# A change to a kernel

A Trainium2 kernel in raw Bass. Each change is traced through the code before it is run; then its result is given, and at the end why.

## The inputs

From the reference program:

~~~python
D_MODEL = 1024
BATCH = 1
SEQ = 256
DEPTH = 2
DEC_BATCH = 1
DEC_SEQ = 256
PAST_LEN = 128
N_EVEN = (DEPTH + 1) // 2
N_ODD = DEPTH // 2
ALPHA = (2.0 * DEPTH) ** 0.25
BETA = (8.0 * DEPTH) ** -0.25
LN_EPS = 1e-5
D_FF = 2816
CONV_W = 4
CONV_PAD_LEFT = 2
ML_WIDTH = D_MODEL
ML_HEADS = 4
ML_DH = ML_WIDTH // ML_HEADS
ML_QKV_BLOCK = 4
ML_NBLK = ML_WIDTH // ML_QKV_BLOCK
ML_CHUNK = 128
LRU_WIDTH = D_MODEL
LRU_BLOCKS = 16
LRU_BDIM = LRU_WIDTH // LRU_BLOCKS
LRU_C = 8.0
HG_HEADS = 8
HG_DH = 128
HG_WIDTH = HG_HEADS * HG_DH
HG_CHUNK = 16
RET_HEADS = 4
RET_DK = 256
RET_DV = 256
RET_QK_WIDTH = RET_HEADS * RET_DK
RET_WIDTH = RET_HEADS * RET_DV
RET_CHUNK = 128
ROPE_BASE = 10000.0
EVEN_SIZES = [ML_WIDTH, ML_WIDTH, LRU_WIDTH, LRU_WIDTH]
ODD_SIZES = [HG_WIDTH] * 5 + [RET_QK_WIDTH, RET_QK_WIDTH, RET_WIDTH, RET_WIDTH]
EVEN_IN = sum(EVEN_SIZES)
ODD_IN = sum(ODD_SIZES)
kernel_name = 'hybrid_bidir_mlstm_rglru_hgrn2_retnet_encoder'
~~~

The reference program's inputs, by name, type and shape:

~~~text
x_prompt: float32 [1, 256, 1024]
x_sample: float32 [1, 256, 1024]
ffn_a_w_in: float32 [2, 1024, 5632]
ffn_a_w_out: float32 [2, 2816, 1024]
ffn_b_w_in: float32 [2, 1024, 5632]
ffn_b_w_out: float32 [2, 2816, 1024]
ln_g: float32 [2, 3, 1024]
ln_b: float32 [2, 3, 1024]
ev_w_in: float32 [1, 1024, 4096]
ev_w_out: float32 [1, 2048, 1024]
ml_conv_w: float32 [1, 4, 1024]
ml_conv_b: float32 [1, 1024]
ml_wq: float32 [1, 256, 4, 4]
ml_wk: float32 [1, 256, 4, 4]
ml_wv: float32 [1, 256, 4, 4]
ml_w_ig: float32 [1, 2, 3072, 4]
ml_b_ig: float32 [1, 2, 4]
ml_w_fg: float32 [1, 2, 3072, 4]
ml_b_fg: float32 [1, 2, 4]
ml_norm_g: float32 [1, 1024]
lru_conv_w: float32 [1, 4, 1024]
lru_conv_b: float32 [1, 1024]
lru_w_a: float32 [1, 2, 16, 64, 64]
lru_b_a: float32 [1, 2, 1024]
lru_w_x: float32 [1, 2, 16, 64, 64]
lru_b_x: float32 [1, 2, 1024]
lru_lambda: float32 [1, 2, 1024]
od_w_in: float32 [1, 1024, 9216]
od_w_out: float32 [1, 2048, 1024]
hg_lb_logits: float32 [2, 1024]
hg_norm_g: float32 [1, 1024]
ret_norm_g: float32 [1, 1024]
~~~

## The kernel

This version passes the check below. Parts that the changes do not touch are left out, as marked.

~~~python
from contextlib import ExitStack
import concourse.bass as bass
import numpy as np
from concourse import mybir
F32 = mybir.dt.float32
F32R = mybir.dt.float32r
U8 = mybir.dt.uint8
ALU = mybir.AluOpType
ACT = mybir.ActivationFunctionType
P = 128
SEQS, L = 2, 256
T = SEQS * L
SB = L // P
NB = SEQS * SB
D = 1024
KD = D // P
# ... lines 17 to 24 left out
NH = 4
HT = 2
HG = 8
# ... lines 28 to 30 left out
SUB_POOL = (4, 5, 6, 7)
LOW_DVE = (4, 7)
# ... lines 33 to 38 stand in the diff
                  ("lb", 2 * KD), ("hg_g", KD), ("ret_g", KD)):
    VEC[_name] = sum(n for _, n in VEC.values()), _n
# ... lines 41 to 47 left out
def build(nc, a):
    off = [(nc.sbuf_base + 63) // 64 * 64]
    def at(name, shape, dt, where):
        return nc.alloc_sbuf_tensor_at(name, shape, dt, offset=where)
# ... lines 52 to 56 left out
    def sb(name, shape, dt=F32, area=off):
        t = at("sb_" + name, shape, dt, area[0])
        area[0] += size(shape, dt)
        assert area[0] <= nc.sbuf_usable_end, (name, area[0], nc.sbuf_usable_end)
        return t
    w4 = sb("w4", [P, 3, KD, 4])
# ... lines 63 to 70 left out
    con = sb("con", [P, NC - P])
    mean_r = sb("mean_r", [P, P], F32R)
# ... lines 73 to 79 stand in the diff
    gT = sb("gT", [P, 2, NB, NH])
    odd_area = [off[0]]
# ... lines 82 to 89 stand in the diff
    fa = [free]
    hh = sb("hh", [P, FT, T], F32R, fa)
    hl = sb("hl", [P, FT, T], F32R, fa)
    sg = sb("sg", [P, 2, T], F32, fa)
    hf = sb("hf", [P, 2, T], F32, fa)
    lt = at("sb_lt", [P, 4, T], F32, fa[0] - 4 * T * 4)
# ... lines 96 to 101 stand in the diff
    yB = ma[0]
    yhB = sb("yhB", [P, KD, T], F32R, ma)
    ylB = sb("ylB", [P, KD, T], F32R, ma)
    q_all = at("sb_q_all", [P, KD, T], F32, free)
    k_all = at("sb_k_all", [P, KD, T], F32, free + KD * T * 4)
    tmp = ma[0]
    va = [tmp]
    vT = sb("vT", [P, NB, D], F32, va)
    e0 = [ev_area[0] - 4 * T * 4]
    cc = sb("cc", [P, T], F32, e0)
    cv = sb("cv", [P, SEQS, L], F32, e0)
    gw = sb("gw", [P, 2, P], F32, e0)
    bd = sb("bd", [P, 3, P], F32, e0)
    assert e0[0] <= ev_area[0]
    e1 = [va[0]]
    gf = at("sb_gf", [NH, 2, T], F32, ev_area[0] - 2 * T * 4)
    th = sb("th", [P, 2, 2, T], F32, e1)
# ... lines 119 to 121 left out
    e2 = [e1[0]]
    lx = sb("lx", [P, SEQS, L], F32, e1)
# ... lines 124 to 130 stand in the diff
    rec = sb("rec", [P, 2, T], F32, e3)
    att = sb("att", [P, SEQS, SB, L], F32, e3)
# ... lines 133 to 138 left out
    gst = at("sb_gst", [P, KD, T], F32, yB + KD * T * 4)
    vst = at("sb_vst", [P, KD, NB, P], F32, yB)
# ... lines 141 to 145 left out
    KQ = sb("KQ", [P, 2, 2, T], F32, ha)
# ... lines 147 to 152 left out
    ks = sb("ks", [P, T], F32, ha)
# ... lines 154 to 181 left out
    with ExitStack() as ctx:
        ps = ctx.enter_context(nc.psum_tensor("ps", [P, 8, T], F32))
        def sem(name):
            return ctx.enter_context(nc.semaphore("s_" + name))
        const_in, odd_in, out_done = sem("const_in"), sem("odd_in"), sem("out_done")
        x_in = [[sem(f"x_in{q}_{k}") for k in range(0, KD, 2)] for q in range(SEQS)]
        raw_in, bd_in = [sem("raw_in0"), sem("raw_in1")], sem("bd_in")
        hi_done, lo_done, w_used = sem("hi_done"), sem("lo_done"), sem("w_used")
        prep_d, prep_a = sem("prep_d"), sem("prep_a")
        step_done = sem("step_done")
        y_done, mean_mm, sum_done, sq_done = sem("y_done"), sem("mean_mm"), sem("sum_done"), sem("sq_done")
        centre_in, mean_r_in = sem("centre_in"), sem("mean_r_in")
        var_mm, var_in, rstd_done = sem("var_mm"), sem("var_in"), sem("rstd_done")
        half_mm, y6_done, sq6_done = sem("half_mm"), sem("y6_done"), sem("sq6_done")
        msq_done, mean_ev, sub_done, sub_pool = sem("msq_done"), sem("mean_ev"), sem("sub_done"), sem("sub_pool")
        x_dve, x_act, xh_done, xl_pool, xl_dve = (sem(n) for n in ("x_dve", "x_act", "xh_done", "xl_pool", "xl_dve"))
        scaled = sem("scaled")
# ... lines 199 to 207 stand in the diff
            sem(n) for n in ("den_mm", "abs_done", "dmax_done", "att_done", "z_done"))
        pv_mm, hv_done, hsq_done = (sem(n) for n in ("pv_mm", "hv_done", "hsq_done"))
        hvar_mm, hvar_in, hrstd_done = sem("hvar_mm"), sem("hvar_in"), sem("hrstd_done")
        mix_done = sem("mix_done")
        lzero, lu_ev, lx_done, lg_mm, gelu_done, lt_done = (
            sem(n) for n in ("lzero", "lu_ev", "lx_done", "lg_mm", "gelu_done", "lt_done"))
        la_done, lw_done, lsq_done, lix_done = (
            sem(n) for n in ("la_done", "lw_done", "lsq_done", "lix_done"))
        a_sig, a_i, a_q, a_kq, a_g, a_vt_mm, a_vt = (
            sem(n) for n in ("a_sig", "a_i", "a_q", "a_kq", "a_g", "a_vt_mm", "a_vt"))
        a_diag_mm, a_diag, a_cp, a_lv_mm, a_up, a_pred = (
            sem(n) for n in ("a_diag_mm", "a_diag", "a_cp", "a_lv_mm", "a_up", "a_pred"))
        a_off_mm, a_off, a_pv, a_sq, a_var, a_vin, a_rstd = (
            sem(n) for n in ("a_off_mm", "a_off", "a_pv", "a_sq", "a_var", "a_vin", "a_rstd"))
        r_q, r_k, rv_ev, rg_ev, rvt_mm, rvt_ev, rqk_mm, ratt_done, rz_ev, rz_done = (
            sem(n) for n in ("r_q", "r_k", "rv_ev", "rg_ev", "rvt_mm", "rvt_ev", "rqk_mm", "ratt_done", "rz_ev",
                             "rz_done"))
        rsq_done = sem("rsq_done")
# ... lines 226 to 240 left out
        EV_F = (26, 27, 28, 29, 30, 33, 38, 39)
        EV_F_BANKS = (0, 1, 0, 1, 0, 1, 6, 0)
        LRU_BANKS, QKV_BANKS = (5, 3, 4, 7), (3, 4, 5)
# ... lines 244 to 322 left out
        def _(pool):
            pool.sem_inc(lo_done, 2)
            def lo(kt, sl):
                pool.wait_ge(hi_done, sl.n + 3)
                n = kt * P
                pool.tensor_tensor(wl[:, sl.par, 0:n], raw[:, sl.par, 0:n], wh[:, sl.par, 0:n].bitcast(F32),
                                   ALU.subtract).then_inc(lo_done, 1)
            def los(n, kt, n0, last, begun=False):
# ... lines 331 to 336 left out
                if last:
                    lo(last, Slot(n0, n // 2 - 1, 2, 2))
            def low_of_x(n, q, tiles):
                g = SEQS * n + q
                for k in tiles:
# ... lines 342 to 344 left out
                    pool.tensor_tensor(xl[:, k, part(q)], x[:, k, part(q)], xh[:, k, part(q)].bitcast(F32),
                                       ALU.subtract).then_inc(xl_pool, 1)
            def centre(ln):
                pool.wait_ge(mean_ev, ln + 1)
                pool.wait_ge(sq_done, KD * ln + KD - 1)
                for k in SUB_POOL:
                    pool.tensor_tensor(x[:, k, part(0)], x[:, k, part(0)], lt[:, 1, part(0)],
                                       ALU.subtract).then_inc(sub_pool, 1)
            for q in range(SEQS):
                lo(KD, Slot(0, 0, 2, q))
# ... lines 355 to 361 stand in the diff
                if kind == "ffn":
                    los(IN_SLOTS, KD, n0, KH, begun=True)
# ... lines 364 to 378 left out
        def _(pe):
            pe.sem_inc(w_used, 2)
            def proj_late(bank, kt, sl, rh, rl, between=()):
                pe.wait_ge(hi_done, sl.n + 3)
                out = ps[:, bank, :]
                for k in range(kt):
                    w_h = wh[:, sl.par, k * P:k * P + P]
                    pe.matmul(out, w_h, rh(k), start=k == 0, stop=False)
                    pe.matmul(out, w_h, rl(k), start=False, stop=False)
                    if k in between:
                        between[k]()
                pe.wait_ge(lo_done, sl.n + 3)
                for k in range(kt):
                    mm = pe.matmul(out, wl[:, sl.par, k * P:k * P + P], rh(k), start=False, stop=k == kt - 1)
                mm.then_inc(w_used, 1)
            def proj(bank, kt, sl, rh, rl, start=True, stop=True, ks=None):
                first, end = ks or (0, kt)
                if first == 0:
                    pe.wait_ge(hi_done, sl.n + 3)
                    pe.wait_ge(lo_done, sl.n + 3)
                out = ps[:, bank, :]
                for k in range(first, end):
                    w_h, w_l = (w[:, sl.par, k * P:k * P + P] for w in (wh, wl))
                    pe.matmul(out, w_h, rh(k), start=start and k == 0, stop=False)
                    pe.matmul(out, w_l, rh(k), start=False, stop=False)
                    mm = pe.matmul(out, w_h, rl(k), start=False, stop=stop and k == kt - 1)
                if end == kt:
                    mm.then_inc(w_used, 1)
# ... lines 407 to 414 left out
            def pair(banks, sls, n, rest=None):
# ... lines 416 to 461 left out
                for k in range(KD - 2, KD):
                    low_in(1, k)
                    mm = mul(0, 1, wh, xl, k, stop=k == KD - 1)
                mm.then_inc(w_used, 1)
                for k in range(KD):
                    mul(1, 1, wl, xh, k)
                    mm = mul(1, 1, wh, xl, k, stop=k == KD - 1)
# ... lines 469 to 480 left out
            def out_phase(ln, n0, kt, parts, second_half=None):
# ... lines 482 to 515 left out
                def half_of(b, q, first, end):
# ... lines 517 to 521 left out
                    for k in range(first, end):
# ... lines 523 to 526 left out
                        mm = pe.matmul(out, w_h, y_l, start=False, stop=k == kt - 1)
                    return mm
                def late_half(kh, between):
# ... lines 530 to 537 left out
                    for k in range(kt):
                        if k == kt - 4:
                            between()
                        mm = pe.matmul(out, wl[:, sl.par, k * P:k * P + P], rh(False)(k)[:, part(0)], start=False,
                                       stop=k == kt - 1)
                    return mm
                def half(q, kh, first, end):
                    sl, (rh, rl) = Slot(n0, last, 2 * per, per + kh), parts[kh]
                    out = ps[:, 5 - q, part(q)]
                    for k in range(first, end):
# ... lines 548 to 551 left out
                        mm = pe.matmul(out, w_h, y_l, start=False, stop=kh == per - 1 and k == kt - 1)
# ... lines 553 to 609 left out
            def even(n0, st, rest):
                def sl(j):
                    return Slot(n0, 0, 2, j)
                def lru_gates(t):
                    pe.wait_ge(lx_done, t + 1)
                    pe.wait_ge(bd_in, 32 * (t + 1))
                    for g, bank in enumerate(LRU_BANKS):
                        if t >= 1:
                            if g < 3:
                                pe.wait_ge((vt_ev, q_ev, k_ev)[g], t)
                            else:
                                pe.wait_ge(lt_done, 4 * t)
                        pe.matmul(ps[:, bank, :], lbd[:, g, :], lx[:].rearrange("p s t -> p (s t)"),
                                  start=True, stop=True).then_inc(lg_mm, 1)
                def inner(t):
                    bq, bk, bv = QKV_BANKS
                    u = um[:, :, 2:2 + L]
# ... lines 627 to 638 stand in the diff
                                       start=True, stop=True)
                    mm.then_inc(vt_mm, 1)
# ... lines 641 to 661 left out
                def keys_queries(h):
                    for q in range(SEQS):
                        for sb_ in range(SB):
                            for z in range(HT):
                                o = q * L + sb_ * P
                                mm = pe.matmul(ps[:, 6 + q, sb_ * L:(sb_ + 1) * L], k_all[:, HT * h + z, o:o + P],
                                               q_all[:, HT * h + z, q * L:(q + 1) * L],
                                               start=z == 0, stop=z == HT - 1)
                    mm.then_inc(qk_mm, 1)
                pe.wait_ge(rows_a, 7)
# ... lines 672 to 674 left out
                pe.wait_ge(g_done, 1)
                for d in range(2):
                    for b in range(NB):
                        o = (d * NB + b) * NH
                        mm = pe.transpose(ps[:, 4, o:o + NH], gi[:, d, b * P:(b + 1) * P], ident[0:NH, 0:NH])
                mm.then_inc(gT_mm, 1)
                def early_out(f, ks=None):
                    def y_b(k):
# ... lines 683 to 705 stand in the diff
                    elif h == 1:
                        pe.wait_ge(part_in, 2)
# ... lines 708 to 714 left out
                    for d, E in enumerate((Ef, Eb)):
                        pe.wait_ge(s_done, 2 * h + d + 1)
                        for q in range(SEQS):
                            pe.matmul(ps[:, 2 + d, q * L:(q + 1) * L], cn("ones"), E[:, q, 0:L], start=True, stop=False)
                            o = q * L + (P if d == 0 else 0)
# ... lines 720 to 725 stand in the diff
                        early_out(4)
                    elif h == 2:
# ... lines 728 to 746 left out
                    for z in range(HT):
                        for q in range(SEQS):
                            for sb_ in range(SB):
                                o = (HT * h + z) * P
                                mm = pe.matmul(ps[:, 2 + z, q * L:(q + 1) * L], vT[:, q * SB + sb_, o:o + P],
                                               att[:, q, sb_, :], start=sb_ == 0, stop=sb_ == SB - 1)
                    mm.then_inc(pv_mm, 1)
# ... lines 754 to 765 left out
            def odd(n0, st, rest):
                def sl(j):
                    return Slot(n0, 0, 2, j)
# ... lines 769 to 772 left out
                def turn_i(h):
                    pe.wait_ge(a_i, h + 1)
                    for b_ in range(NB):
                        mm = pe.transpose(ps[:, 3, b_ * P:(b_ + 1) * P], hi_[:, b_ * P:(b_ + 1) * P], ident)
# ... lines 777 to 781 left out
                def mix(h):
                    last = h == HG - 1
# ... lines 784 to 789 left out
                    def turn_v():
                        pe.wait_ge(rv_ev, h + 1)
                        for b_ in range(NB):
                            mm = pe.transpose(ps[:, 4, b_ * P:(b_ + 1) * P], rv[:, b_ * P:(b_ + 1) * P], ident)
# ... lines 794 to 801 left out
                    for b_ in range(NB):
                        c = slice(b_ * P, (b_ + 1) * P)
                        mm = pe.matmul(ps[:, 5, c], ks[:, c], hq[:, c], start=True, stop=True)
                    mm.then_inc(a_diag_mm, 1)
                    for l in range(LEVELS):
# ... lines 807 to 813 left out
                        for b_ in range(NB):
                            c = slice(b_ * P, (b_ + 1) * P)
                            mm = pe.matmul(ps[:, 6 - l % 2, c], KQ[:, l % 2, 0, c], KQ[:, l % 2, 1, c],
# ... lines 817 to 879 left out
                def scores(r, bank):
                    for q in range(SEQS):
                        for sb_ in range(SB):
                            for z in range(HT):
                                o = q * L + sb_ * P
                                mm = pe.matmul(ps[:, bank + q, sb_ * L:(sb_ + 1) * L], rk[:, r % 2, z, o:o + P],
                                               rq[:, r % 2, z, q * L:(q + 1) * L], start=z == 0, stop=z == HT - 1)
                    mm.then_inc(rqk_mm, 1)
                def values(r, bank):
                    pe.wait_ge(ratt_done, r + 1)
                    for z in range(HT):
                        for q in range(SEQS):
                            for sb_ in range(SB):
                                mm = pe.matmul(ps[:, bank + z, q * L:(q + 1) * L], vst[:, HT * r + z, q * SB + sb_, :],
# ... lines 894 to 940 left out
            for st, (kind, n0, fi) in enumerate(stages):
                if kind == "ffn":
                    ffn_in(fi, n0, st, rest)
                    if st == 0:
                        pe.wait_ge(const_in, 16 * 8)
                        pe.wait_ge(mean_r_in, 1)
# ... lines 947 to 951 left out
                else:
# ... lines 953 to 955 left out
                    def y(fresh):
                        def tile(k):
                            if fresh and k in (0, KD - HT):
                                pe.wait_ge(mix_done, mixed - (k == 0))
# ... lines 960 to 970 left out
        def _(act):
            def split(kt, sl):
                act.wait_ge(raw_in[sl.par], 16 * (sl.half + 1))
                act.wait_ge(w_used, sl.n + 1)
                act.activation(wh[:, sl.par, 0:kt * P], raw[:, sl.par, 0:kt * P], ACT.Copy).then_inc(hi_done, 1)
            def ln_and_exp():
                act.preload_act_table_set("natural_log_exp_and_others")
            def used(sl):
                act.wait_ge(w_used, sl.n + 3)
# ... lines 980 to 986 stand in the diff
                act.activation(sp[:, 1, :], sp[:, 1, :], ACT.Exp, scale=-1.0).then_inc(prep_a, 1)
                act.wait_ge(prep_a, 2)
                act.activation(sp[:, 1, :], sp[:, 1, :], ACT.Ln, bias=1.0).then_inc(prep_a, 1)
                act.wait_ge(prep_d, 1)
                act.activation(lb[:, 0:2, :], lb[:, 0:2, :], ACT.Exp).then_inc(prep_a, 1)
            def ffn(fi, n0, nxt, ln):
                def tile(i, b, after, begun=False):
                    if not begun:
                        split(KD, Slot(n0, i, 4, 2 * b + 1))
                    split(after, Slot(n0, i, 4, 2 * b + 2))
# ... lines 997 to 1009 left out
            def out_splits(n0, kt, ln, n=OUT_SLOTS, begun=1):
                for j in range(begun, 5):
                    split(kt, Slot(n0, 0, 2, j))
                    if j == n // KD + 1:
                        act.wait_ge(y_done, YN * ln + 3)
                        act.activation(xh[:, 0, :], x[:, 0, :], ACT.Copy).then_inc(centre_in, 1)
# ... lines 1016 to 1019 left out
            def layer_norm(ln, kind):
# ... lines 1021 to 1024 left out
                def last(q):
# ... lines 1026 to 1078 left out
            def even(n0):
                def sl(j):
                    return Slot(n0, 0, 2, j)
# ... lines 1082 to 1088 left out
                def decay_root(t):
                    act.wait_ge(lw_done, 2 * t + 2)
                    act.activation(th[:, 0, :, :], th[:, 0, :, :], ACT.Sqrt, scale=0.25).then_inc(lsq_done, 1)
                def gelu(t):
                    used(sl(ev_g(t)))
                    if t >= 1:
                        act.wait_ge(mix_done, t)
                    act.activation(lgl[:], ps[:, 2, :], ACT.Gelu_apprx_tanh).then_inc(gelu_done, 1)
                def decay(t):
                    act.wait_ge(lt_done, 4 * t + 2)
                    for d in range(2):
                        act.activation(la[:, d, :], th[:, 0, d, :], ACT.Exp,
                                       scale=sp[:, 1, d * KD + t:d * KD + t + 1],
                                       bias=sp[:, 1, d * KD + t:d * KD + t + 1]).then_inc(la_done, 1)
                    act.wait_ge(la_done, 2 * t + 2)
                    for d in range(2):
                        act.activation(th[:, 0, d, :], th[:, 0, d, :], ACT.Tanh,
                                       scale=sp[:, 2, d * KD + t:d * KD + t + 1],
                                       bias=sp[:, 2, d * KD + t:d * KD + t + 1]).then_inc(lw_done, 1)
                def lru_in(t):
# ... lines 1109 to 1113 left out
                    act.activation(lum[:, :, 2:2 + L], seqs(ps[:, 1, :]), ACT.Copy).then_inc(lu_ev, 1)
                lru_in(0)
                for t in range(KD):
                    last = t == KD - 1
                    if t == 0:
                        split(KD, sl(2))
# ... lines 1120 to 1122 left out
                    else:
                        act.wait_ge(vt_mm, t)
# ... lines 1125 to 1141 stand in the diff
                    if not last:
                        split(KD, sl(ev_u(t + 1) + 2))
                    decay(t)
                    decay_root(t)
                    if not last:
                        gelu(t)
                        if t >= 1:
                            split(KD, sl(ev_g(t) + 2))
                        inner_out(t)
                    else:
# ... lines 1152 to 1157 stand in the diff
                    act.activation(gf[:, d, :], ps[y:y + NH, 6, :], ACT.Identity, bias=gb[y:y + NH, 0:1]).then_inc(rows_a, 1)
                act.wait_ge(rows_a, 2)
                act.activation(g1[:], gf[:], ACT.Abs).then_inc(rows_a, 1)
                act.wait_ge(rows_a, 3)
                act.activation(g1[:], g1[:], ACT.Exp, scale=-1.0).then_inc(rows_a, 1)
                act.wait_ge(rows_a, 4)
                act.activation(g2[:], g1[:], ACT.Ln, bias=1.0).then_inc(rows_a, 1)
                for d in range(2):
# ... lines 1166 to 1192 stand in the diff
                        act.wait_ge(den_mm, 2 * h + d + 1)
                        act.activation(rec[:, d, :], ps[:, 2 + d, :], ACT.Abs).then_inc(abs_done, 1)
                    split(KD, sl(slots[h][0] + 2))
                    split(KD, sl(slots[h][1] + 2))
                    if h >= 1:
                        head_rstd(h - 1, rs[:])
                    if h >= 2:
                        act.wait_ge(mix_done, KD + h - 1)
                        gate(h, 0)
                        gate(h, 1)
                    split(KD, sl(slots[h][2] + 2))
# ... lines 1204 to 1207 left out
                    act.activation(k_all[:, HT * h:HT * h + HT, :], ps[:, 2:4, :], ACT.Copy).then_inc(hv_done, 1)
# ... lines 1209 to 1214 left out
            def odd(n0):
                def sl(j):
                    return Slot(n0, 0, 2, j)
                def ahead(j):
                    split(KD, sl(j + 2))
                def value(h):
# ... lines 1221 to 1223 left out
                    act.activation(hi_[:], ps[:, 3, :], ACT.Copy).then_inc(a_i, 1)
# ... lines 1225 to 1341 left out
        def _(dve):
            steps = [0]
            def step(ins, n=None):
                steps[0] += 1
                ins.then_inc(step_done, 1)
                dve.wait_ge(step_done, steps[0] + loop[0])
# ... lines 1348 to 1546 left out
            def even(n0):
# ... lines 1548 to 1563 left out
                def recurrent_out(t):
# ... lines 1565 to 1568 left out
                    dve.tensor_tensor(ylB[:, t, :], ix[:, 0, :], yhB[:, t, :].bitcast(F32),
                                      ALU.subtract).then_inc(mix_done, 1)
                def lru_conv(t):
                    dve.wait_ge(lu_ev, t + 1)
                    if t >= 1:
                        dve.wait_ge(lg_mm, 4 * t)
                    conv(lum, lx, "lru_cw", "lru_cb", t).then_inc(lx_done, 1)
                def value_centre(h):
                    v = vT[:, :, HT * h * P:HT * (h + 1) * P]
                    dve.wait_ge(vt_ev, HT * h + HT)
                    step(dve.tensor_reduce(vmean[:], v, mybir.AxisListType.X, ALU.add))
# ... lines 1580 to 1586 stand in the diff
                        dve.tensor_tensor(bd[:, j, :].rearrange("p (b d) -> p b d", d=4),
                                          w4[:, j, t, None, :].to_broadcast([P, 32, 4]),
                                          cn("bd")[:, :, None].to_broadcast([P, 32, 4]), ALU.mult)
                    dve.tensor_copy(gw[:].rearrange("p c (y n) -> p c y n", y=4)[:, :, :, 0:NH],
                                    wf[:, :, t, :, :]).then_inc(bd_done, 1)
                    if t >= 1:
# ... lines 1593 to 1598 stand in the diff
                    dve.scalar_tensor_tensor(ix, ix, 1.0, x_, ALU.add, ALU.mult).then_inc(lix_done, 1)
                    if t >= 2 and t % 2 == 0:
                        value_centre(t // 2 - 1)
                    dve.wait_ge(lix_done, t + 1)
                    if t < KD - 1:
# ... lines 1604 to 1611 stand in the diff
                    for q in range(SEQS):
                        for d in range(2):
                            def way(t_):
                                return t_ if d == 0 else t_[:, ::-1]
                            c = slice(q * L, (q + 1) * L)
                            ins = dve.tensor_tensor_scan(way(dst[:, d, c]), d0(d, c, way), way(d1(d, c)), 0.0, op0, op1)
                    return ins
                ones = cn("ones")[0:NH, 0:1].to_broadcast([NH, L])
                step(scan(g2, lambda d, c, way: ones, lambda d, c: gf[:, d, c], ALU.mult, ALU.add))
# ... lines 1621 to 1630 stand in the diff
                    dve.scalar_tensor_tensor(x[:, f, :], x[:, f, :], ALPHA, ps[:, EV_F_BANKS[f], :], ALU.mult,
                                             ALU.add).then_inc(part_in, 1)
                for h in range(NH):
                    for d, E in enumerate((Ef, Eb)):
                        dve.wait_ge(mb_mm, 2 * h + d + 1)
                        for q in range(SEQS):
                            own_, other = (0, 1) if d == 0 else (1, 0)
                            full, part = gT[:, d, q * SB + own_, h:h + 1], gT[:, d, q * SB + other, h:h + 1]
# ... lines 1639 to 1641 left out
                            m = 0 if d == 0 else L + P
                            ins = dve.scalar_tensor_tensor(E[:, q, L:L + P], ps[:, 2 + d, o:o + P], part,
# ... lines 1644 to 1649 stand in the diff
                    dve.wait_ge(qk_mm, h + 1)
                    for d, E in enumerate((Ef, Eb)):
                        dve.wait_ge(e_done, 2 * h + d + 1)
                        o1, o2 = (0, L + P) if d == 0 else (L, 0)
# ... lines 1654 to 1659 stand in the diff
                        dve.wait_ge(abs_done, 2 * h + d + 1)
                        dve.tensor_tensor(rec[:, d, :], rec[:, d, :], ps[:, 4 + d, :], ALU.max).then_inc(dmax_done, 1)
                        dve.wait_ge(dmax_done, 2 * h + d + 1)
                        step(dve.reciprocal(rec[:, d, :], rec[:, d, :]))
                        r = seqs(rec[:, d, :])
                        if d == 0:
# ... lines 1666 to 1687 left out
            def odd(n0):
# ... lines 1689 to 1786 left out
                def ret(r):
                    c, more = NH + r, r < NH - 1
                    dve.wait_ge(rqk_mm, r + 1)
                    for st in range(SB):
                        o = 2 * L + 3 * P * r + P * (1 - st)
                        at = 4 if r == 0 else 6
# ... lines 1793 to 1830 left out
def _host_constants():
    s, t = np.arange(P)[:, None], np.arange(P)[None, :]
    con = np.zeros((P, NC), np.float32)
# ... lines 1834 to 1841 left out
    tri = np.zeros((P, 2 * L), np.float32)
    tri[:, 0:P][s > t] = -1e30
    tri[:, L + P:][s < t] = -1e30
    put("tri", tri)
    put("bd", np.arange(P)[:, None] // 4 == np.arange(32)[None, :])
# ... lines 1847 to 1855 stand in the diff
    decay = np.zeros((NH, P, 3 * P))
    for h in range(NH):
        def both(diff):
            fwd = np.where(diff >= 0, np.exp(np.minimum(diff * lg[h], 0.0)), 0.0)
            bwd = np.where(diff <= 0, np.exp(np.minimum(-diff * lg[NH - 1 - h], 0.0)), 0.0)
            return (fwd + bwd) / np.sqrt(HT * P)
        decay[h] = np.concatenate([both((t - s) * 1.0 - P), both((t - s) * 1.0), both((t - s) * 1.0 + P)], 1)
    odc = np.concatenate([np.cos(ang), np.sin(ang), decay.transpose(1, 0, 2).reshape(P, -1)], 1).astype(np.float32)
    return con, pmask, sel, odc
def _layout(v):
    def cols(w):
        return np.asarray(w).reshape(-1, P).T
# ... lines 1868 to 1871 left out
    v = {k: np.asarray(w) for k, w in v.items()}
    x_in = np.concatenate([v["x_prompt"][0], v["x_sample"][0]], 0).T.reshape(KD, P, T)
# ... lines 1874 to 1893 left out
    f, at = odo[0::2], 5 + 7 * HG - 1
    od = np.concatenate([od[:at]] + [w for r in range(NH) for w in (od[at + 4 * r:at + 4 * r + 4], f[2 * r:2 * r + 2])])
    every = list(range(KD))
    con, pmask, sel, odc = _host_constants()
    vec = np.concatenate([cols(v[n]) for n in (
        "ln_g", "ln_b", "ml_conv_w", "ml_conv_b", "ml_norm_g", "lru_conv_w", "lru_conv_b", "lru_b_a", "lru_b_x",
        "lru_lambda", "hg_lb_logits", "hg_norm_g", "ret_norm_g")], 1)
    w4 = np.stack([v[n].reshape(KD, P, 4) for n in ("ml_wq", "ml_wk", "ml_wv")]).transpose(2, 0, 1, 3)
    wg = np.stack([v["ml_w_ig"][0, 0], v["ml_w_fg"][0, 0], v["ml_w_ig"][0, 1], v["ml_w_fg"][0, 1]], 1)
    wg = wg.reshape(3, KD, 32, 1, 4, 4 * NH).repeat(4, 3).reshape(3, KD, P, 4, 4 * NH).transpose(2, 0, 1, 4, 3)
    gb = np.zeros((P, 1), np.float32)
# ... lines 1905 to 1928 left out
~~~

## The check

Each version is built for the chip and then run in the instruction-level simulator with its race detector on. The run must end, and the outputs must be finite and agree with the reference within bounds. A version can fail by a data race, a semaphore race, a deadlock, NaN or inf, wrong values, a read of memory that it has not written, or a refusal by the build. The simulator fills memory that was never written with NaN and refuses most reads of bytes that still belong to an earlier tile.

## Change 1, to the kernel above

~~~diff
--- before.py
+++ after.py
@@ -33,6 +33,7 @@
 LOW_POOL = tuple(k for k in range(KD) if k not in LOW_DVE)
 YN = KD + 1
 PAD = 3
+LOW = 32
 VEC = {}
 for _name, _n in (("ln_g", 6 * KD), ("ln_b", 6 * KD), ("ml_cw", 4 * KD), ("ml_cb", KD), ("ml_g", KD),
                   ("lru_cw", 4 * KD), ("lru_cb", KD), ("b_a", 2 * KD), ("b_x", 2 * KD), ("lam", 2 * KD),
@@ -73,7 +74,7 @@
     vec = sb("vec", [P, NV])
     pmask = sb("pmask", [P, LEVELS, P], U8)
     gb = sb("gb", [P, 1])
-    sel = sb("sel", [NH, NH, P])
+    sel = sb("sel", [LOW + NH, NH, P], F32R)
     sp = sb("sp", [P, 3, 2 * KD])
     hbias = sb("hbias", [P, 4 * KD])
     lb = sb("lb", [P, 3, KD])
@@ -82,8 +83,8 @@
     odc = sb("odc", [P, NO], F32, odd_area)
     vmean = sb("vmean", [P, NB], F32, odd_area)
     ev_area = [off[0]]
-    negM = sb("negM", [NH, 2, T], F32, ev_area)
-    thr = sb("thr", [NH, 2, T], F32, ev_area)
+    negM = sb("negM", [LOW + NH, 2, T], F32R, ev_area)
+    thr = sb("thr", [LOW + NH, 2, T], F32R, ev_area)
     mask_f = at("sb_mask_f", [P, LEVELS, P], F32, off[0])
     mean_f = at("sb_mean_f", [P, P], F32, off[0] + LEVELS * P * 4)
     free = (max(odd_area[0], ev_area[0]) + 511) // 512 * 512
@@ -96,6 +97,7 @@
     wgs = sb("wgs", [P, 3, KD, 4 * NH, 4], F32, fa)
     wgp = sb("wgp", [P, KD, 4 * NH, 4], F32, fa)
     wgr = sb("wgr", [P, 2, KD, 4 * NH], F32, fa)
+    sel_f = sb("sel_f", [LOW + NH, NH, P], F32, fa)
     ma = [free]
     yhA = sb("yhA", [P, KD, T], F32R, ma)
     ylA = sb("ylA", [P, KD, T], F32R, ma)
@@ -124,7 +126,8 @@
     lum = sb("lum", [P, SEQS, L + PAD + 1], F32, e1)
     lbd = sb("lbd", [P, 4, P], F32, e1)
     um = sb("um", [P, SEQS, L + PAD + 1], F32, e1)
-    gi = sb("gi", [NH, 2, T], F32, e2)
+    gi = at("sb_gi", [NH, 2, T], F32, e2[0] - 256)
+    e2[0] += 4 * 2 * T
     g1 = sb("g1", [NH, 2, T], F32, e2)
     g2 = sb("g2", [NH, 2, T], F32, e2)
     e3 = [va[0]]
@@ -199,9 +202,9 @@
         silu_done, glu_done, h_done = sem("silu_done"), sem("glu_done"), sem("h_done")
         um_zero, u_ev, c_lin, c_done, bd_done = sem("um_zero"), sem("u_ev"), sem("c_lin"), sem("c_done"), sem("bd_done")
         q_mm, k_mm, q_ev, k_ev = (sem(n) for n in ("q_mm", "k_mm", "q_ev", "k_ev"))
-        vt_mm, vt_ev = sem("vt_mm"), sem("vt_ev")
-        rows_a, g_done, marg_done, thr_done, gT_mm, gT_ev = (
-            sem(n) for n in ("rows_a", "g_done", "marg_done", "thr_done", "gT_mm", "gT_ev"))
+        vt_mm, vt_ev, gates_mm = sem("vt_mm"), sem("vt_ev"), sem("gates_mm")
+        rows_a, g_done, negM_done, marg_done, thr_done, thr_zero, thr_hi, thr_lo, gT_mm, gT_ev = (
+            sem(n) for n in ("rows_a", "g_done", "negM_done", "marg_done", "thr_done", "thr_zero", "thr_hi", "thr_lo", "gT_mm", "gT_ev"))
         mb_mm, part_in, qk_mm, t_done, e_done, s_done = (
             sem(n) for n in ("mb_mm", "part_in", "qk_mm", "t_done", "e_done", "s_done"))
         den_mm, abs_done, dmax_done, att_done, z_done = (
@@ -355,7 +358,7 @@
                 low_of_x(0, q, LOW_POOL)
             pool.dma_start(con[:], a["con"][:, 0:NC - P]).then_inc(const_in, 16)
             pool.dma_start(mean_f[:], a["con"][:, NC - P:NC]).then_inc(const_in, 16)
-            for t, name in ((vec, "vec"), (mask_f, "pmask"), (w4, "w4"), (wgs, "wgs"), (gb, "gb"), (sel, "sel")):
+            for t, name in ((vec, "vec"), (mask_f, "pmask"), (w4, "w4"), (wgs, "wgs"), (gb, "gb"), (sel_f, "sel")):
                 pool.dma_start(t[:], a[name]).then_inc(const_in, 16)
             for st, (kind, n0, fi) in enumerate(stages):
                 more = st < len(stages) - 1
@@ -627,12 +630,17 @@
                     pe.wait_ge(bd_done, t + 1)
                     pe.wait_ge(c_done, t + 1)
                     pe.wait_ge(u_ev, t + 1)
+                    def gate_rows():
+                        pe.matmul(ps[:, 6, :], gw[:, 0, :], cc[:], start=t == 0, stop=False)
+                        return pe.matmul(ps[:, 6, :], gw[:, 1, :], u, start=False, stop=t == KD - 1)
+                    if t == KD - 1:
+                        gate_rows().then_inc(gates_mm, 1)
                     pe.wait_ge(lt_done, 4 * t + 2)
                     pe.matmul(ps[:, bq, :], bd[:, 0, :], cc[:], start=True, stop=True).then_inc(q_mm, 1)
                     pe.wait_ge(lt_done, 4 * t + 3)
                     pe.matmul(ps[:, bk, :], bd[:, 1, :], cc[:], start=True, stop=True).then_inc(k_mm, 1)
-                    pe.matmul(ps[:, 6, :], gw[:, 0, :], cc[:], start=t == 0, stop=False)
-                    pe.matmul(ps[:, 6, :], gw[:, 1, :], u, start=False, stop=t == KD - 1)
+                    if t < KD - 1:
+                        gate_rows()
                     for b in range(NB):
                         o = 2 + (b % SB) * P
                         mm = pe.matmul(ps[:, bv, b * P:(b + 1) * P], um[:, b // SB, o:o + P], bd[:, 2, :],
@@ -683,23 +691,25 @@
                         if f == 0 and k in (0, KD - 1):
                             pe.wait_ge(mix_done, KD - (k == 0))
                         return yhB[:, k, :]
-                    proj(EV_F_BANKS[f], KD, sl(EV_F[f]), y_b, lambda k: ylB[:, k, :], ks=ks)
+                    if f == 0:
+                        proj_late(EV_F_BANKS[f], KD, sl(EV_F[f]), y_b, lambda k: ylB[:, k, :])
+                    else:
+                        proj(EV_F_BANKS[f], KD, sl(EV_F[f]), y_b, lambda k: ylB[:, k, :], ks=ks)
                 pe.wait_ge(vt_ev, KD)
                 for h in range(NH):
                     if h >= 1:
                         pe.wait_ge(hv_done, h)
                     else:
-                        pe.wait_ge(marg_done, 1)
+                        pe.wait_ge(negM_done, 2)
                         pe.wait_ge(gelu_done, KD)
                     for d in range(2):
                         pe.matmul(ps[:, 2 + d, :], sel[:, h, :], negM[:, d, :], start=True, stop=True).then_inc(mb_mm, 1)
+                    def margin():
+                        for d in range(2):
+                            pe.matmul(ps[:, 4 + d, :], sel[:, h, :], thr[:, d, :], start=True, stop=True)
                     if h >= 1:
                         pe.wait_ge(dmax_done, 2 * h)
-                    else:
-                        pe.wait_ge(thr_done, 1)
-                        pe.wait_ge(gT_ev, 1)
-                    for d in range(2):
-                        pe.matmul(ps[:, 4 + d, :], sel[:, h, :], thr[:, d, :], start=True, stop=True)
+                        margin()
                     if h == 0:
                         pe.wait_ge(z_done, 2)
                         early_out(0)
@@ -720,6 +730,9 @@
                             mm = pe.matmul(ps[:, 2 + d, o:o + P], cn("ones"), E[:, q, L:L + P], start=False, stop=True)
                         mm.then_inc(den_mm, 1)
                     if h == 0:
+                        pe.wait_ge(thr_lo, 1)
+                        pe.wait_ge(gT_ev, 1)
+                        margin()
                         early_out(1)
                     elif h == 1:
                         pe.wait_ge(part_in, 3)
@@ -980,7 +993,8 @@
             def constants():
                 act.wait_ge(const_in, 16 * 8)
                 act.activation(mean_r[:], mean_f[:], ACT.Copy).then_inc(mean_r_in, 1)
-                act.wait_ge(mean_r_in, 1)
+                act.activation(sel[:], sel_f[:], ACT.Copy).then_inc(mean_r_in, 1)
+                act.wait_ge(mean_r_in, 2)
                 lam = vc("lam", 0, 2 * KD)
                 act.activation(sp[:, 1, :], lam, ACT.Abs).then_inc(prep_a, 1)
                 act.wait_ge(prep_a, 1)
@@ -1125,17 +1139,22 @@
                         act.wait_ge(c_lin, t)
                     act.activation(um[:, :, 2:2 + L], seqs(ps[:, 0, :]), ACT.Copy).then_inc(u_ev, 1)
                     split(KD, sl(ev_m(t) + 2))
-                    if t >= 1:
-                        act.wait_ge(mix_done, t)
-                    for g in range(2):
-                        for d in range(2):
-                            act.wait_ge(lg_mm, 4 * t + 2 * g + d + 1)
-                            act.activation(th[:, g, d, :], ps[:, LRU_BANKS[2 * g + d], :], ACT.Tanh, scale=0.5,
-                                           bias=hbias[:, (2 * g + d) * KD + t:(2 * g + d) * KD + t + 1]).then_inc(lt_done, 1)
+                    def lru_tanh():
+                        if t >= 1:
+                            act.wait_ge(mix_done, t)
+                        for g in range(2):
+                            for d in range(2):
+                                act.wait_ge(lg_mm, 4 * t + 2 * g + d + 1)
+                                act.activation(th[:, g, d, :], ps[:, LRU_BANKS[2 * g + d], :], ACT.Tanh, scale=0.5,
+                                               bias=hbias[:, (2 * g + d) * KD + t:(2 * g + d) * KD + t + 1]).then_inc(lt_done, 1)
+                    if not last:
+                        lru_tanh()
                     if 1 <= t < KD - 1:
                         lru_in(t + 1)
                     act.wait_ge(c_lin, t + 1)
                     act.activation(seqs(cc[:]), cv[:], ACT.Silu, bias=vc("ml_cb", t)).then_inc(c_done, 1)
+                    if last:
+                        lru_tanh()
                     if t == 0:
                         lru_in(1)
                         split(KD, sl(4))
@@ -1152,6 +1171,7 @@
                         split(KD, sl(ev_g(t) + 2))
                 ln_and_exp()
                 act.wait_ge(lix_done, KD)
+                act.wait_ge(gates_mm, 1)
                 act.wait_ge(vt_mm, KD)
                 for d in range(2):
                     y = 32 * (2 * d + 1)
@@ -1166,27 +1186,32 @@
                     y = 64 * d
                     act.activation(gi[:, d, :], ps[y:y + NH, 6, :], ACT.Identity, bias=gb[y:y + NH, 0:1]).then_inc(rows_a, 1)
                 inner_out(KD - 1)
-                split(KD, sl(EV_F[0]))
                 gelu(KD - 1)
-                split(KD, sl(EV_F[1]))
-                act.wait_ge(gT_mm, 1)
-                act.activation(gT[:].rearrange("p d b h -> p (d b h)"), ps[:, 4, 0:2 * NB * NH],
-                               ACT.Copy).then_inc(gT_ev, 1)
-                act.wait_ge(marg_done, 1)
-                act.activation(thr[:], g1[:], ACT.Exp).then_inc(thr_done, 1)
                 def gate(h, z):
                     used(sl(EV_Z[h, z]))
                     bank = 1 if (h, z) == (1, 0) else 0 if (h, z) == (1, 1) else z
                     act.activation(zs[h % 2][:, z, :], ps[:, bank, :], ACT.Sigmoid).then_inc(z_done, 1)
-                act.wait_ge(thr_done, 1)
+                act.wait_ge(rows_a, 7)
                 gate(0, 0)
                 gate(0, 1)
+                act.wait_ge(gT_mm, 1)
+                act.activation(gT[:].rearrange("p d b h -> p (d b h)"), ps[:, 4, 0:2 * NB * NH],
+                               ACT.Copy).then_inc(gT_ev, 1)
                 ln_and_exp()
+                act.wait_ge(marg_done, 1)
+                split(KD, sl(EV_F[0]))
                 slots = {0: (26, 27, 28), 1: (29, 30, 31, 32), 2: (33, 34, 35), 3: (36, 37, 38)}
                 for h in range(NH):
                     for d, E in enumerate((Ef, Eb)):
                         act.wait_ge(t_done, 2 * h + d + 1)
                         act.activation(E[:], E[:], ACT.Exp).then_inc(e_done, 1)
+                    if h == 0:
+                        act.wait_ge(marg_done, 2)
+                        act.activation(g2[:], g2[:], ACT.Exp).then_inc(thr_done, 1)
+                        act.wait_ge(thr_done, 1)
+                        act.wait_ge(thr_zero, 1)
+                        act.activation(thr[0:NH, :, :], g2[:], ACT.Copy).then_inc(thr_hi, 1)
+                        split(KD, sl(EV_F[1]))
                     if h >= 1:
                         act.wait_ge(att_done, h)
                     for d in range(2):
@@ -1580,7 +1605,7 @@
                     step(dve.tensor_scalar(vmean[:], vmean[:], 1.0 / (HT * P), None, ALU.mult))
                     step(dve.tensor_tensor(v, v, vmean[:, :, None].to_broadcast([P, NB, HT * P]), ALU.subtract))
                 lru_conv(0)
-                for t in range(KD):
+                def inner_conv(t):
                     if t >= 1:
                         dve.wait_ge(vt_mm, t)
                     for j in range(3):
@@ -1593,6 +1618,9 @@
                         dve.wait_ge(c_done, t)
                     dve.wait_ge(u_ev, t + 1)
                     conv(um, cv, "ml_cw", None, t).then_inc(c_lin, 1)
+                for t in range(KD):
+                    if t < KD - 1:
+                        inner_conv(t)
                     dve.wait_ge(lt_done, 4 * t + 4)
                     dve.wait_ge(lx_done, t + 1)
                     x_ = lx[:].rearrange("p s t -> p (s t)")[:, None, :].to_broadcast([P, 2, T])
@@ -1604,8 +1632,12 @@
                         lru_conv(t + 1)
                     scaled_input(t)
                     scans(t)
+                    if t == KD - 2:
+                        inner_conv(t + 1)
                     if t < KD - 1:
                         recurrent_out(t)
+                dve.wait_ge(vt_mm, KD)
+                step(dve.memset(negM[:].bitcast(F32), 0.0))
                 dve.wait_ge(rows_a, 5)
                 step(dve.scalar_tensor_tensor(gf[:], gf[:], 0.0, g2[:], ALU.min, ALU.subtract))
                 def scan(dst, d0, d1, op0, op1):
@@ -1621,10 +1653,12 @@
                 dve.wait_ge(rows_a, 7)
                 dve.tensor_tensor(gi[:], gi[:], g2[:], ALU.subtract).then_inc(g_done, 1)
                 dve.wait_ge(g_done, 1)
-                step(scan(g1, lambda d, c, way: way(gi[:, d, c]), lambda d, c: gi[:, d, c], ALU.max, ALU.max))
-                step(dve.tensor_scalar(negM[:], g1[:], -1.0, None, ALU.mult))
-                step(dve.tensor_tensor(g1[:], negM[:], g2[:], ALU.subtract))
-                dve.tensor_scalar(g1[:], g1[:], 88.0, None, ALU.min).then_inc(marg_done, 1)
+                step(scan(gf, lambda d, c, way: way(gi[:, d, c]), lambda d, c: gi[:, d, c], ALU.max, ALU.max))
+                m_hi, m_lo = negM[0:NH, :, :], negM[LOW:LOW + NH, :, :]
+                dve.tensor_scalar(m_hi, gf[:], -1.0, None, ALU.mult).then_inc(negM_done, 1)
+                dve.wait_ge(negM_done, 1)
+                dve.scalar_tensor_tensor(m_lo, gf[:], -1.0, m_hi.bitcast(F32), ALU.mult, ALU.subtract).then_inc(negM_done, 1)
+                dve.scalar_tensor_tensor(g2[:], gf[:], -1.0, g2[:], ALU.mult, ALU.subtract).then_inc(marg_done, 1)
                 dve.wait_ge(gT_ev, 1)
                 def early_out(f):
                     dve.wait_ge(w_used, Slot(n0, 0, 2, EV_F[f]).n + 3)
@@ -1644,6 +1678,9 @@
                                                            tri[:, m:m + P], ALU.add, ALU.min)
                         ins.then_inc(t_done, 1)
                     if h == 0:
+                        dve.wait_ge(marg_done, 1)
+                        dve.tensor_scalar(g2[:], g2[:], 88.0, None, ALU.min).then_inc(marg_done, 1)
+                        dve.memset(thr[:].bitcast(F32), 0.0).then_inc(thr_zero, 1)
                         recurrent_out(KD - 1)
                     else:
                         square_sum(h - 1, q_all[:, HT * (h - 1):HT * h, :])
@@ -1654,6 +1691,10 @@
                         dve.tensor_tensor(E[:, :, 0:L], E[:, :, 0:L], ps[:, 6:8, o1:o1 + L], ALU.mult)
                         dve.tensor_tensor(E[:, :, L:L + P], E[:, :, L:L + P], ps[:, 6:8, o2:o2 + P],
                                           ALU.mult).then_inc(s_done, 1)
+                    if h == 0:
+                        dve.wait_ge(thr_hi, 1)
+                        dve.tensor_tensor(thr[LOW:LOW + NH, :, :], g2[:], thr[0:NH, :, :].bitcast(F32),
+                                          ALU.subtract).then_inc(thr_lo, 1)
                     if h < NH - 1:
                         early_out((0, 3, 5)[h])
                     for d, E in enumerate((Ef, Eb)):
@@ -1847,9 +1888,9 @@
     pmask = np.zeros((P, LEVELS, P), np.float32)
     for l in range(LEVELS):
         pmask[:, l, :] = (s >> (l + 1) == t >> (l + 1)) & (s >> l != t >> l)
-    sel = np.zeros((NH, NH, P), np.float32)
+    sel = np.zeros((LOW + NH, NH, P), np.float32)
     for h in range(NH):
-        sel[h, h, :] = 1.0
+        sel[h, h, :] = sel[LOW + h, h, :] = 1.0
     half = HT * P // 2
     ang = np.arange(L, dtype=np.float64)[None, :] * 10000.0 ** (-np.arange(half, dtype=np.float64)[:, None] / half)
     lg = np.log(1.0 - 2.0 ** (-5.0 - np.arange(NH, dtype=np.float64)))
~~~

### Trace

1. Hunks in order.
   - `LOW = 32` is new.
   - `sel`, `negM` and `thr` become 36-partition F32R tensors with unchanged bytes per partition.
   - `sel_f` (2048 B) joins the `fa` area.
   - `gi` moves from `sb(..., e2)` to an explicit address, `e2[0] - 256`, with `e2[0]` still advanced by 4096.
   - New semaphores: `gates_mm`, `negM_done`, `thr_zero`, `thr_hi`, `thr_lo`.
   - The pool DMA fills `sel_f`.
   - PE: gate rows move earlier for t = 7, `proj_late` serves f = 0, and the margin for h = 0 moves after `den_mm`.
   - ACT: a `sel` copy, `lru_tanh` after Silu for t = 7, a `gates_mm` wait, reordered splits, and the `thr` work.
   - DVE: `inner_conv(7)` moves before t = 7, `negM` gets a memset, the running maximum goes into `gf`, and there are hi/lo pieces.
   - Host: `sel` gets rows 32 to 35.

2. `sel`: the DMA fills `sel_f` with the same `const_in` increment, so the total of 8 transfers (con, mean_f, six others) stays 16*8. ACT waits for 16*8 and copies all 36 rows. Rows 4 to 31 are zero from the host. PE waits `mean_r_in` 1, which the earlier ACT copy of `mean_r` meets, and ACT itself waits for 2. ACT is strict FIFO, so the two increments arrive in program order. Closed by `act.wait_ge(mean_r_in, 2)`, which precedes every later ACT signal.

3. `negM` bytes: `ev_area` holds `negM` (4096 B) and then `thr` (4096 B). `e0` starts at `ev_area[0] - 4 * T * 4`, which is 8192 below the end, so `cc` and `cv` lie on `negM`, while `gw` and `bd` lie on `thr`. `gf` at end - 4096 is also on `thr`. Does the new memset strike a live `cc`? DVE first does `dve.wait_ge(vt_mm, KD)`. The Trainium skill's TensorE page states that matmuls start and complete in program order, so the q, k and gate matmuls of t = 7 are complete. `cv` was read by the Silu before `c_done` 8, which PE awaited. Closed.

4. `thr` bytes: the memset covers `gf`. Its last readers are the hi operation, the lo operation and the `g2` operation with `marg_done` 1, all on DVE. At h = 0, `dve.wait_ge(marg_done, 1)` precedes the clamp and the memset. ACT writes rows 0:4 after `thr_zero` 1, DVE writes rows 32:36 after `thr_hi` 1, and PE reads after `thr_lo` 1. All 36 rows are written, 28 of them zero. Both DVE inputs of the lo operations start at partition 0, so they share a quadrant, and the output at 32 is a legal start. Closed.

5. Numerics: m_hi is -gf rounded to F32R and m_lo is the residue -gf - m_hi. Selecting both through K = 36 sums them. The margin becomes min(-gf - g2, 88), then Exp, with the same formula as before. Values are sound if the bytes are intact.

6. Deadlock at h = 0: ACT runs `gelu(7)`, the gates, `gT_ev`, waits `marg_done` 1, then splits slot 26. DVE reaches `marg_done` 1 before waiting `gT_ev`. PE needs `negM_done` 2 for mb, `z_done` 2, then slot 26. DVE yields `t_done`, then `thr_zero`, then `mix_done` 8. ACT yields `e_done` and `thr_hi`. DVE yields `s_done` and `thr_lo`. PE sends `den_mm` and then waits `thr_lo`. No cycle shows.

7. The t = 7 reorder: `inner_conv(7)` after `scans(6)` needs `u_ev` 8, `vt_mm` 7 and `c_done` 7. ACT gives `u_ev` 8 before waiting `c_lin` 8, and `mix_done` 7 is first asked for in `lru_tanh`, after Silu. `recurrent_out(6)` follows `inner_conv(7)`, so it is reached. PE takes the q bank on `lt_done` 30, after it has issued the gate rows that fire `gates_mm`. Closed.

8. `gi`: `e2 = [e1[0]]` is taken just after `th` (8192 B) and the lines left out before it, and `lx` starts exactly at `e2[0]`. The tensor is 2*512*4 = 4096 B, so it now spans `e2[0]` - 256 to `e2[0]` + 3840. The old span began at `lx`. The lowest 256 B (d = 0, columns 0 to 63) may lie under the last buffer put in `e1` before `e2`. What is there? `th`, `la` and `lgl` are the LRU tensors not declared elsewhere in print; the exact order of the last two is in left-out lines.

9. Case `la` last, or `th`: ACT waits `lix_done` 8, `gates_mm` 1, `vt_mm` 8, and then writes `gf`, `g1`, `g2`, and `gi` with `rows_a` 6 and 7. DVE fires `lix_done` 8 first and only afterwards runs `scaled_input(7)` and `scans(7)`. The ACT chain to `gi` up to `rows_a` 7 contains no wait on DVE after `lix_done` 8. A write of `gi[:, 0, 0:64]` on partitions 0 to 3 is therefore unordered with the scan accesses. If the scan result lies there, it also has to last until `recurrent_out(7)` inside h = 0.

10. Case `lgl` last: its final 256 B are columns 448 to 511. After `gi` is written, ACT executes `gelu(KD - 1)`, whose waits are `w_used` and `mix_done` 7, and writes `lgl` on all partitions. DVE meanwhile does `dve.tensor_tensor(gi[:], gi[:], g2[:]...)` after `rows_a` 7, then the scan reading `gi`, and PE transposes `gi` after `g_done` 1. ACT's `gT_mm` wait stands after the gelu, and nothing makes the gelu wait for those readers. Again two unordered accesses. `gelu` also destroys `gi` values, or the DVE subtraction destroys gelu values.

11. Could the 256 B be idle padding? `e2` copies the running end of the allocator, and `sb` adds exactly `size(shape, dt)`. The printed shapes around it are multiples of 512 B, so no gap of 256 B is visible. Old `gi` over `lx` was covered by `lix_done` 8, which says nothing about what DVE does later to the bytes below it.

12. Rest: `g1` begins at `e2[0]` + 4096 and `g2` at + 8192, unchanged, so `gi` does not meet them. `proj_late` for f = 0 calls `y_b(0)` and `y_b(7)` twice, and its `mix_done` waits are then already met.

13. Weighing: the hi/lo splitting, counts and order hold. The shifted `gi` reaches 256 B into an LRU buffer still in use at t = 7, with no wait between ACT and DVE on either plausible layout. Wrong values could follow from the same overlap, but the race detector should meet the unordered pair first. The left-out allocation lines leave slight doubt. The forecast is a data race.

Verdict before the run: it fails with a data race (chance of passing: 6 in 100).

### Result

The version failed with a data race.

~~~text
PsumBankConflict: PSUM bank conflict (core 0): DVE READ(ps) and the earlier PE WRITE(ps) both use PSUM bank 4, partitions 0-31, and nothing orders them: the earlier instruction is PE instruction #2526 and engine DVE is only synchronized with PE instructions through #2521.
Prior Instruction I-3140 :  PE Matmult wait:S[s_gT_ev]>=1 out=[dt.float32@ps_set+2048:[[4096, 128], [1, 512]]] in=[dt.float32r@sb_thr_70_set:[[1024, 36], [1, 512]], dt.float32r@sb_sel_62_set:[[512, 36], [1, 128]]] start_tensor_calc=True stop_tensor_calc=True tile_size=(64, 128) tile_position=(0, 0) 
Current Instruction I-12768 : DVE TensorTensor wait:S[s_abs_done]>=1 out=[dt.float32@sb_rec_104_set:[[1024, 128], [1, 512]]] in=[dt.float32@sb_rec_104_set:[[1024, 128], [1, 512]], dt.float32@ps_set+2048:[[4096, 128], [1, 512]]] op=AluOpType.max  update:S[s_dmax_done]++1
~~~

## Trying a fix

The message names a DVE read of PSUM bank 4, the `ALU.max` on `rec` after `abs_done` 1, and an earlier PE matmul, #2526, of `sel` and `thr` after `gT_ev` 1. DVE is ordered only through PE #2521. Before the change the margin matmuls of h = 0 stood in front of the matmul that fires `den_mm`, so `den_mm`, then `abs_done`, covered them. The change calls `margin()` for h = 0 after `den_mm`. ACT can fire `abs_done` 1 from `den_mm` 1, and DVE then reads bank 4 while nothing orders the margin write. Bank 5 at d = 1 has the same gap. A repair has to signal completion of each margin matmul to DVE. Moving `margin()` back would undo the delay that the change wants, so a semaphore `thr_mm` carries it.

~~~diff
--- before.py
+++ after.py
@@ -203,5 +203,5 @@
         um_zero, u_ev, c_lin, c_done, bd_done = sem("um_zero"), sem("u_ev"), sem("c_lin"), sem("c_done"), sem("bd_done")
         q_mm, k_mm, q_ev, k_ev = (sem(n) for n in ("q_mm", "k_mm", "q_ev", "k_ev"))
-        vt_mm, vt_ev, gates_mm = sem("vt_mm"), sem("vt_ev"), sem("gates_mm")
+        vt_mm, vt_ev, gates_mm, thr_mm = sem("vt_mm"), sem("vt_ev"), sem("gates_mm"), sem("thr_mm")
         rows_a, g_done, negM_done, marg_done, thr_done, thr_zero, thr_hi, thr_lo, gT_mm, gT_ev = (
             sem(n) for n in ("rows_a", "g_done", "negM_done", "marg_done", "thr_done", "thr_zero", "thr_hi", "thr_lo", "gT_mm", "gT_ev"))
@@ -707,5 +707,5 @@
                     def margin():
                         for d in range(2):
-                            pe.matmul(ps[:, 4 + d, :], sel[:, h, :], thr[:, d, :], start=True, stop=True)
+                            pe.matmul(ps[:, 4 + d, :], sel[:, h, :], thr[:, d, :], start=True, stop=True).then_inc(thr_mm, 1)
                     if h >= 1:
                         pe.wait_ge(dmax_done, 2 * h)
@@ -1700,4 +1700,5 @@
                     for d, E in enumerate((Ef, Eb)):
                         dve.wait_ge(abs_done, 2 * h + d + 1)
+                        dve.wait_ge(thr_mm, 2 * h + d + 1)
                         dve.tensor_tensor(rec[:, d, :], rec[:, d, :], ps[:, 4 + d, :], ALU.max).then_inc(dmax_done, 1)
                         dve.wait_ge(dmax_done, 2 * h + d + 1)
~~~

Each head adds two increments, one per bank, so `2 * h + d + 1` names exactly the margin matmul whose bank DVE reads. No cycle appears: DVE fires `thr_lo` before this wait, and for later heads `margin()` stands behind waits for the previous head's `hv_done` and `dmax_done`. One semaphore more should fit. The shift of `gi` by 256 bytes stays a doubt because what lies below is left out, but its accesses precede the reported read and drew no report. A pass is likely. Chance of passing: 74 in 100.

The patched version passed the check.

The pass confirms that the added waits close the gap on banks 4 and 5; the patched version was not run on a chip. The patch cures the fault and keeps the later `margin()` of head 0. For h >= 1 the wait on `thr_mm` adds nothing, since `den_mm` already follows the margin there. The pass also bears out leaving `gi` where the change put it; no other printed place shows this slip.

## Why change 1 failed

The deciding rule, stated by the message, is that two engines on one bank and quadrant need an order. The Trainium skill's PSUM page agrees and adds that hardware does not arbitrate. Before the change `abs_done` gave that order through PE's in-order completion. A chip is exposed too: DVE could read bank 4 before the margin arrives, or collide with its write (not run).

The trace in hindsight. The forecast outcome was right, but by a wrong cause: steps 8 to 10 and 13 blame `gi`. Step 6 wrote "PE sends `den_mm` and then waits `thr_lo`", the very order at fault, but tested it only for a cycle.

Step 11, "The printed shapes around it are multiples of 512 B", is false: `lum` and `um` each take 2*260*4 = 2080 B per partition. Step 13, "counts and order hold", is false as to the order: DVE's read of bank 4 has none after the margin matmul.

Steps 8 to 10 guess that a buffer ends at `e2[0]`; those allocation lines are left out. The patched version keeps the same `gi` address, so the check reports no race there; what lies under the 256 B stays unprinted. Step 13's claim that `gi` reaches into a buffer "still in use at t = 7, with no wait between ACT and DVE" is therefore not borne out.

To carry over. When an access moves past the instruction whose completion semaphore used to cover it, check every conflicting access on another engine that relied on that signal, and follow its wait chain to the exact instruction reached. In PSUM, accesses of two engines that nothing orders conflict when they share a bank and quadrant, even at different addresses.
